# A change to a kernel

A Trainium2 kernel in raw Bass. Each change is traced through the code before it is run; then its result is given, and at the end why.

## The inputs

From the reference program:

~~~python
D_MODEL = 2048
BATCH = 1
SEQ = 256
DEPTH = 1
D_MIX = D_MODEL
CONV_WIDTH = D_MIX // 4
CONV_GROUPS = 4
CONV_GROUP_DIM = CONV_WIDTH // CONV_GROUPS
CONV_K = 3
ATTN_HEAD_DIM = 64
ATTN_HEADS = (D_MIX // 4) // ATTN_HEAD_DIM
ATTN_KV_HEADS = 2
ATTN_WIDTH = ATTN_HEADS * ATTN_HEAD_DIM
ATTN_KV_WIDTH = ATTN_KV_HEADS * ATTN_HEAD_DIM
WINDOW = 128
ATTN_BLOCK = 128
GDN_HEAD_DIM = 128
GDN_WIDTH = D_MIX - CONV_WIDTH - ATTN_WIDTH
GDN_HEADS = GDN_WIDTH // GDN_HEAD_DIM
GDN_CONV_K = 4
GDN_CHUNK = 64
D_FF = 4 * D_MODEL
EPS = 1e-6
IN_SPLITS = (CONV_WIDTH, CONV_WIDTH, CONV_WIDTH,
             ATTN_WIDTH, ATTN_KV_WIDTH, ATTN_KV_WIDTH,
             GDN_WIDTH, GDN_WIDTH, GDN_WIDTH, GDN_WIDTH,
             GDN_HEADS, GDN_HEADS)
D_IN = sum(IN_SPLITS)
kernel_name = "hybrid_parallel_heads_conv_swa_gdn"
_drawn_inputs = setup_inputs
def setup_inputs(seed: int = 0) -> dict:
    key = jax.random.key(seed)
    ks = jax.random.split(key, 18)
    f32 = jnp.float32
    def nrm(k, shape, scale):
        return jax.random.normal(k, shape, f32) * scale
    def gain(k, shape):
        return 1.0 + 0.05 * jax.random.normal(k, shape, f32)
    dt = jnp.exp(jax.random.uniform(ks[12], (DEPTH, GDN_HEADS), f32, math.log(1e-3), math.log(1e-1)))
    return {
        "x": nrm(ks[0], (BATCH, SEQ, D_MODEL), 1.0),
        "norm1_g": gain(ks[1], (DEPTH, D_MODEL)),
        "w_in": nrm(ks[2], (DEPTH, D_MODEL, D_IN), D_MODEL ** -0.5),
        "conv_w": nrm(ks[3], (DEPTH, CONV_K, CONV_WIDTH), CONV_K ** -0.5),
        "conv_out_g": gain(ks[4], (DEPTH, CONV_WIDTH)),
        "q_norm_g": gain(ks[5], (DEPTH, ATTN_HEAD_DIM)),
        "k_norm_g": gain(ks[6], (DEPTH, ATTN_HEAD_DIM)),
        "attn_sinks": nrm(ks[7], (DEPTH, ATTN_HEADS), 1.0),
        "attn_out_g": gain(ks[8], (DEPTH, ATTN_WIDTH)),
        "gdn_conv_w": nrm(ks[9], (DEPTH, GDN_CONV_K, 3 * GDN_WIDTH), GDN_CONV_K ** -0.5),
        "gdn_A_log": jnp.log(jax.random.uniform(ks[10], (DEPTH, GDN_HEADS), f32, 1.0, 16.0)),
        "gdn_dt_bias": dt + jnp.log(-jnp.expm1(-dt)),
        "gdn_norm_g": gain(ks[11], (DEPTH, GDN_HEAD_DIM)),
        "w_out": nrm(ks[13], (DEPTH, D_MIX, D_MODEL), D_MIX ** -0.5),
        "norm2_g": gain(ks[14], (DEPTH, D_MODEL)),
        "w_up": nrm(ks[15], (DEPTH, D_MODEL, D_FF), D_MODEL ** -0.5),
        "w_down": nrm(ks[16], (DEPTH, D_FF, D_MODEL), D_FF ** -0.5),
    }
def setup_inputs(seed=0):
    import zlib
    import numpy as np
    out = dict(_drawn_inputs(seed))
    spreads = {}
    factors = {'conv_out_g': 2.78, 'attn_sinks': 64.0, 'attn_out_g': 2.87, 'gdn_norm_g': 2.981}
    for name, (base, spread) in spreads.items():
        noise = np.random.default_rng([zlib.crc32(name.encode()), seed]).standard_normal(out[name].shape)
        drawn = base * np.exp(spread * noise) if base else spread * noise
        out[name] = __import__('jax').numpy.asarray(drawn.astype(out[name].dtype))
    for name, factor in factors.items():
        out[name] = (out[name] * factor).astype(out[name].dtype)
    return out
~~~

## The kernel

This version passes the check below. Parts that the changes do not touch are left out, as marked.

~~~python
from contextlib import ExitStack
from math import log
import concourse.bass as bass
from concourse import mybir
F32 = mybir.dt.float32
F32R = mybir.dt.float32r
ALU = mybir.AluOpType
ACT = mybir.ActivationFunctionType
AX_X = mybir.AxisListType.X
P = 128
EPS = 1e-6
NEG = -1e30
LOWEST = -3e38
LN_EXP = "natural_log_exp_and_others"
SILU = "silu_and_others"
def build(nc, x, norm1_g, w_in, conv_w, conv_out_g, q_norm_g, k_norm_g, attn_sinks, attn_out_g,
          gdn_conv_w, gdn_A_log, gdn_dt_bias, gdn_norm_g, w_out, norm2_g, w_up, w_down, out):
    S, D = x.shape[1], x.shape[2]
    FF = w_up.shape[2]
    MT = S // P
    KT = D // P
    NB = 512
    CT = NB // P
    KPC = 2
    CPB = KT // KPC
    RING = 4
    AHEAD = 3
    assert S == 256 and D == 2048 and FF % NB == 0 and MT == 2
    CONV_W = D // 4
    HA, DA = attn_sinks.shape[1], q_norm_g.shape[1]
    KV = 2
    HG, DG = gdn_A_log.shape[1], gdn_norm_g.shape[1]
    GDN_W = HG * DG
    assert DG == P and 2 * DA == P and HG == 8 and HA == 8 and CONV_W == NB and HA * DA == NB
    AT_Q = 3 * CONV_W
    AT_K = AT_Q + HA * DA
    KVW = 2 * KV * DA
    GD_Q = AT_K + KVW
    GD_K, GD_V, GD_Z = GD_Q + GDN_W, GD_Q + 2 * GDN_W, GD_Q + 3 * GDN_W
    GD_B = GD_Q + 4 * GDN_W
    BA = 2 * HG
    BLOCKS = [("kv", AT_K), ("aq", AT_Q),
# ... lines 43 to 46 left out
    NBLK = len(BLOCKS)
    AT_KV, AT_AQ, AT_CC, AT_CX, AT_CB, AT_Z = 0, 1, 8, 9, 10, 11
    QUADS = [1, 0, 2, 3]
    CPG = CT // KPC
    NCB = D // NB
    C_OUT = NBLK * CPB
    C_MLP = C_OUT + len(QUADS) * NCB * CPG
    C_LAST_QUAD = C_MLP - NCB * CPG
    FB = FF // NB
    C_LOOP = C_MLP + CPB
    PER = CPB + NCB * CPG
    TURNS = FB - 1
    C_LAST = C_LOOP + PER * TURNS
    CHUNKS = C_LAST + NCB * CPG
    G_MLP = len(QUADS) * NCB
    assert PER % RING == 0 and C_LOOP % RING == 0
    A_KV = CPB + 1
    A_Q = 2 * CPB
    A_HEADS = A_Q + 4
    A_STEPS = 8
    A_NORM = A_HEADS + KV * A_STEPS
    GDN_START = [5 * CPB + 6, 5 * CPB + 6 + 29]
    SILU_AT = [5 * CPB + 2, 8 * CPB + 2]
    LEVELS = 7
    def after(b):
        return CPB * (b + 1)
    with ExitStack() as ctx:
        def sb(name, shape, dt=F32):
            return ctx.enter_context(nc.sbuf_tensor(name, shape, dt))
        def sem(name):
            return ctx.enter_context(nc.semaphore(name))
        raw = sb("raw", [P, RING, KPC, NB])
        w_hi = sb("w_hi", [P, RING, KPC, NB], F32R)
        w_lo = sb("w_lo", [P, RING, KPC, NB], F32R)
        x_sb = sb("x_sb", [P, MT, D])
        h_hi = sb("h_hi", [P, KT, S], F32R)
        h_lo = sb("h_lo", [P, KT, S], F32R)
# ... lines 84 to 89 left out
        buf = [sb(f"buf{i}", [P, 2 * NB]) for i in range(4)]
        buf += [x_sb[:, i // 2, (i % 2) * 2 * NB:(i % 2 + 1) * 2 * NB] for i in range(4)]
        half = [sb(f"half{i}", [P, NB]) for i in range(6)]
        ident = sb("ident", [P, P])
# ... lines 94 to 114 left out
        rstd = sb("rstd", [P, MT])
        ba = sb("ba", [P, MT, BA])
        sc = [sb(f"sc{i}", [P, HG, MT]) for i in range(12)]
        e_alog = sb("e_alog", [P, HG])
        beta = sb("beta", [P, HG, MT])
        gate = sb("gate", [P, HG, MT])
        gcum = sb("gcum", [P, HG, MT])
        kdecay = sb("kdecay", [P, HG])
        kdiff = sb("kdiff", [P, HG])
        mx, mxs, nmx, esi, es, den, dsum, rden = (sb(n, [P, 8]) for n in (
            "mx", "mxs", "nmx", "esi", "es", "den", "dsum", "rden"))
        main = ctx.enter_context(nc.psum_tensor("main", [P, 2, MT, NB], F32))
        side = ctx.enter_context(nc.psum_tensor("side", [P, 4, NB], F32))
        N1, N2, CW, CO, AO, GN, QG, KG = KT + 23, 0, KT, KT + 12, KT + 16, KT + 20, KT + 21, KT + 22
        NROWS_B = KG + 1
        GC_TILES = 3 * GDN_W // P
        raw_loaded = [sem(f"raw_loaded{i}") for i in range(RING)]
        hi_ready, lo_ready, chunk_done = sem("hi_ready"), sem("lo_ready"), sem("chunk_done")
        x_loaded = [sem(f"x_loaded{i}") for i in range(NCB)]
        x_back, out_stored = sem("x_back"), sem("out_stored")
        rows_loaded, convw_loaded, heads_loaded = sem("rows_loaded"), sem("convw_loaded"), sem("heads_loaded")
        norm1_loaded = sem("norm1_loaded")
        const_step = sem("const_step")
        cols_turned, cols_ready = sem("cols_turned"), sem("cols_ready")
        ss_act, ss_dve, ssum_ready, rstd_ln, rstd_ready = (sem(n) for n in (
            "ss_act", "ss_dve", "ssum_ready", "rstd_ln", "rstd_ready"))
        h_turned, h_hi_ready, h_lo_ready = (sem(n) for n in ("h_turned", "h_hi_ready", "h_lo_ready"))
        blk_copied, blk_turned, pair_free, group_added = (sem(n) for n in (
            "blk_copied", "blk_turned", "pair_free", "group_added"))
        conv_first, conv_step, silu_done = sem("conv_first"), sem("conv_step"), sem("silu_done")
        gate_dve, gate_act, gate_pe = sem("gate_dve"), sem("gate_act"), sem("gate_pe")
        att_sq, att_sum, att_ln, att_rs, att_qk = (sem(n) for n in (
            "att_sq", "att_sum", "att_ln", "att_rs", "att_qk"))
        att_scores, att_sc, att_nm, att_exp, att_den, att_p = (sem(n) for n in (
            "att_scores", "att_sc", "att_nm", "att_exp", "att_den", "att_p"))
        att_pT, att_pT1, att_pT0, att_o, att_oe, att_on = (sem(n) for n in (
            "att_pT", "att_pT1", "att_pT0", "att_o", "att_oe", "att_on"))
        cm_a, cm_prod, cm_first, cm_step, cm_out, cm_sq, cm_sum, cm_ln, cm_rs, cm_on = (sem(n) for n in (
            "cm_a", "cm_prod", "cm_first", "cm_step", "cm_out", "cm_sq", "cm_sum", "cm_ln", "cm_rs", "cm_on"))
        z_silu, z_prod = sem("z_silu"), sem("z_prod")
        att_scaled = sem("att_scaled")
        ones_ready = sem("ones_ready")
        att_full, att_lo, cm_sqhi, cm_sqlo = (sem(n) for n in ("att_full", "att_lo", "cm_sqhi", "cm_sqlo"))
        mix_hi_ready, mix_lo_ready = sem("mix_hi_ready"), sem("mix_lo_ready")
        (gdn_sq, gdn_sqhi, gdn_sqlo, gdn_sum, gdn_ln, gdn_rs, gdn_kn, gdn_qn, gdn_grow, gdn_brow, gdn_rm, gdn_rm2,
         gdn_eg, gdn_dec, gdn_kb, gdn_vT, gdn_vb, gdn_kbe, gdn_gram, gdn_qk, gdn_AT, gdn_QKT, gdn_ktok,
         gdn_kdec, gdn_Ab, gdn_comb, gdn_combT, gdn_part0, gdn_inv, gdn_half, gdn_invT, gdn_turned, gdn_Al, gdn_Y, gdn_Ysb, gdn_upd, gdn_MT,
         gdn_v0ps, gdn_v0, gdn_Sps, gdn_S, gdn_o0, gdn_kSps, gdn_r1, gdn_v1ps, gdn_v1, gdn_o1ps, gdn_o1,
         gdn_osq, gdn_osqhi, gdn_osqlo, gdn_osum, gdn_oln, gdn_ors, gdn_on) = (sem("gdn_" + n) for n in (
            "sq", "sqhi", "sqlo", "sum", "ln", "rs", "kn", "qn", "grow", "brow", "rm", "rm2",
            "eg", "dec", "kb", "vT", "vb", "kbe", "gram", "qk", "AT", "QKT", "ktok",
            "kdec", "Ab", "comb", "combT", "part0", "inv", "half", "invT", "turned", "Al", "Y", "Ysb", "upd", "MT",
            "v0ps", "v0", "Sps", "S", "o0", "kSps", "r1", "v1ps", "v1", "o1ps", "o1",
            "osq", "osqhi", "osqlo", "osum", "oln", "ors", "on"))
        hid_relu, hid_turned, hid_sq, hid_hi, hid_lo = (sem(n) for n in (
            "hid_relu", "hid_turned", "hid_sq", "hid_hi", "hid_lo"))
        x_dram = x.rearrange("o (m p) d -> (o p) m d", p=P)
        out_dram = out.rearrange("o (m p) d -> (o p) m d", p=P)
        win_v = w_in.rearrange("o (t p) n -> (o p) t n", p=P)
# ... lines 174 to 176 left out
        def flat(t):
            return t.rearrange("p a b -> p (a b)")
        def pair_ps(i):
            return main[:, i].rearrange("p m n -> p (m n)")
        def side_ps(i):
            return side[:, 2 * i:2 * i + 2].rearrange("p m n -> p (m n)")
        def tiles(t, n):
            return t.rearrange("p (a b) -> p a b", a=n)
        def over(t, n):
            return t.unsqueeze(1).to_broadcast([P, n, t.shape[1]])
        def along(t, w):
            return t.unsqueeze(2).to_broadcast([P, t.shape[1], w])
# ... lines 189 to 193 left out
        p0 = tiles(half[0][:], 4)
        def turn_ps(which, j):
            if which == 0:
                return (side_ps(0), pair_ps(1), side_ps(1), side_ps(0))[j]
            return (side_ps(1), side_ps(0), side_ps(1), side_ps(1))[j]
        def turn_block_at(b):
            if b in (AT_KV, AT_AQ):
                return after(b) + 3
            return after(b) + (1 if b < AT_CC else 0)
        def turn_slot(n):
            return C_LAST_QUAD + CPG * n + CPG + (1 if n < NCB - 1 else 2)
        comb = buf[2][:, 0:NB]
        y_sb = buf[2][:, NB:2 * NB]
# ... lines 207 to 209 left out
        def part(l):
            return buf[1][:, (l % 2) * NB:(l % 2 + 1) * NB]
        def token_tile(t, m):
            return t.rearrange("p (h m t) -> p h m t", h=CT, m=MT)[:, :, m]
        def sq_parts(quad):
            quad_tiles = slice(CT * quad, CT * (quad + 1))
            return flat(mix_hi[:, quad_tiles]), flat(mix_lo[:, quad_tiles])
        def block_ps(b):
            return side_ps(0) if b == NBLK - 1 else pair_ps(b % 2)
        def tap(b, k, t):
            first = {"gq": 0, "gk": HG, "gv": 2 * HG}[BLOCKS[b][0]]
            return k * GC_TILES + first + CT * ((b - 2) // 3) + t
        def raw_value(c):
            return 16 * (c // RING + 1) + 16 * min(c // RING + 1, CPB // RING)
        block = ctx.enter_context(nc.Block())
        @block.sync
        def _(sp):
            def load(c, slot, src):
                if c is not None:
                    sp.wait_ge(lo_ready, c)
                sp.dma_start(raw[:, slot], src).then_inc(raw_loaded[slot], 16)
            for c in range(C_OUT):
                b, k = c // CPB, c % CPB
                kind, col = BLOCKS[b]
                rows = slice(KPC * k, KPC * (k + 1))
                if c < NCB:
                    sp.dma_start(x_sb[:, :, c * NB:(c + 1) * NB],
                                 x_dram[:, :, c * NB:(c + 1) * NB]).then_inc(x_loaded[c], 16)
                free = c - RING + 1 if c >= RING else None
                if kind == "kv":
                    if free is not None:
                        sp.wait_ge(lo_ready, free)
                    sp.dma_start(raw[:, c % RING, :, 0:KVW],
                                 win_v[:, rows, col:col + KVW]).then_inc(raw_loaded[c % RING], 16)
                    sp.dma_start(raw[:, c % RING, :, KVW:KVW + BA],
                                 win_v[:, rows, GD_B:GD_B + BA]).then_inc(raw_loaded[c % RING], 16)
                else:
                    load(free, c % RING, win_v[:, rows, col:col + NB])
            for c in range(C_OUT, C_MLP):
                g, k = (c - C_OUT) // CPG, (c - C_OUT) % CPG
                t = QUADS[g // NCB] * CT + k * KPC
                n = g % NCB
                load(c - RING + 1, c % RING, wout_v[:, t:t + KPC, n * NB:(n + 1) * NB])
            for c in range(C_MLP, C_LOOP):
                k = c - C_MLP
                load(c - RING + 1, c % RING, wup_v[:, KPC * k:KPC * (k + 1), 0:NB])
            with sp.Fori(0, TURNS) as it:
                for s in range(PER):
                    free = it * PER + (C_LOOP + s - RING + 1)
                    if s < CPB:
                        src = wup_v[:, KPC * s:KPC * (s + 1), bass.ds(it * NB + NB, NB)]
                    else:
                        n, k = (s - CPB) // CPG, (s - CPB) % CPG
                        src = wdn_v[:, bass.ds(it * CT + k * KPC, KPC), n * NB:(n + 1) * NB]
                    load(free, s % RING, src)
            for c in range(C_LAST, CHUNKS):
                n, k = (c - C_LAST) // CPG, (c - C_LAST) % CPG
                t = (FB - 1) * CT + k * KPC
                load(c - RING + 1, c % RING, wdn_v[:, t:t + KPC, n * NB:(n + 1) * NB])
            for n in range(NCB - 1):
                sp.wait_ge(group_added, G_MLP + NCB * (FB - 1) + n + 1)
                sp.dma_start(out_dram[:, :, n * NB:(n + 1) * NB],
                             x_sb[:, :, n * NB:(n + 1) * NB]).then_inc(out_stored, 16)
            for m in range(MT):
                sp.wait_ge(group_added, G_MLP + NCB * FB + m)
                sp.dma_start(out_dram[:, m, D - NB:D], x_sb[:, m, D - NB:D]).then_inc(out_stored, 16)
            sp.wait_ge(out_stored, 16 * (NCB - 1 + MT))
        N_BASE = 15
        N_CONST = N_BASE + 5 * LEVELS + 3 * (LEVELS - 1)
        @block.gpsimd
        def _(pool):
            steps = [0]
            def step(ins):
                steps[0] += 1
                ins.then_inc(const_step, 1)
                pool.wait_ge(const_step, steps[0])
            def where(t, base, pattern, mult, fill, op=ALU.is_ge):
                step(pool.affine_select(out=t, in_=t, compare_op=op, fill=fill, base=base,
                                        pattern=pattern, channel_multiplier=mult))
            step(pool.memset(ident[:], 1.0))
            where(ident[:], 0, [[-1, P]], 1, 0.0, ALU.is_equal)
            step(pool.memset(eps_col[:], EPS))
            for row, v in ((N2, norm2_g), (CO, conv_out_g), (AO, attn_out_g), (GN, gdn_norm_g)):
                n = v.shape[1] // P
# ... lines 294 to 300 left out
            for i, v in enumerate((gdn_A_log, gdn_dt_bias, attn_sinks)):
                pool.dma_start(heads_bc[:, i], v[0].partition_broadcast(P)).then_inc(heads_loaded, 16)
            step(pool.memset(q_scale[:], -0.5 * log(DG)))
            step(pool.memset(ones[:], 1.0))
            step(pool.memset(upper[:], 1.0))
            where(upper[:], 0, [[1, P]], -1, 0.0)
            step(pool.memset(upper_add[:], 0.0))
            where(upper_add[:], 0, [[1, P]], -1, NEG)
            step(pool.memset(pair_ones[:], 0.0))
# ... lines 310 to 314 left out
            for l in range(LEVELS):
# ... lines 316 to 319 left out
                for j in range(2):
                    first = (1 - j) * w
                    where(blocks[:, :, j, :], -first, [[-2 * w, n], [0, w]], 1, 0.0)
                    where(blocks[:, :, j, :], first + w - 1, [[2 * w, n], [0, w]], -1, 0.0)
            for l in range(1, LEVELS):
                w = 2 ** l
                n = P // (2 * w)
                step(pool.memset(halves[:, l - 1], 1.0))
                blocks = halves[:, l - 1].rearrange("p (n h w) -> p n h w", h=2, w=w)
                where(blocks[:, :, 0, :], 0, [[-2 * w, n], [-1, w]], 1, 0.0)
                where(blocks[:, :, 1, :], w, [[2 * w, n], [1, w]], -1, 0.0)
            def square_of(dst, src, out_sem):
                pool.tensor_tensor(dst, src, src, ALU.mult).then_inc(out_sem, 1)
            def squares_of_keys_and_queries(b):
                if b == 0:
                    pool.wait_ge(att_on, 1)
                    pool.wait_ge(att_scores, KV)
                else:
                    pool.wait_ge(gdn_Y, 6 * b)
                for n in range(2):
                    pool.wait_ge(silu_done, 3 * b + n + 1)
                    square_of((buf[4], buf[0][:])[n], flat(qkv[b][n][:]), gdn_sq)
# ... lines 342 to 344 left out
            for b in range(2):
# ... lines 346 to 348 left out
                if b == 0:
                    pool.wait_ge(att_scores, KV)
                    pool.wait_ge(att_o, KV)
                else:
                    pool.wait_ge(gdn_Y, 6 * b)
                pool.wait_ge(gdn_rm, b + 1)
# ... lines 355 to 359 left out
                for l in range(1, LEVELS):
                    if b == 1 and l == LEVELS - 1:
                        pool.wait_ge(cm_out, 1)
                        square_of(flat(fm_a[:]), flat(fm_b[:]), cm_sq)
# ... lines 364 to 374 left out
        @block.scalar
        def _(act):
            def hi(loaded, slot, n=NB, used=None):
                act.wait_ge(raw_loaded[slot], loaded)
                if used is not None:
                    act.wait_ge(chunk_done, used)
                act.activation(w_hi[:, slot, :, 0:n], raw[:, slot, :, 0:n], ACT.Copy).then_inc(hi_ready, 1)
            def hi_of(c):
                if c < CHUNKS:
                    hi(raw_value(c), c % RING, KVW + BA if c < CPB else NB, c - RING + 1 if c >= RING else None)
            def inverse_root(ps, tmp, scale, waited, value, ln_sem, out_sem, bias=0.0):
                act.wait_ge(waited, value)
                act.activation(tmp, ps, ACT.Ln, scale=scale, bias=eps_col[:, 0:1]).then_inc(ln_sem, 1)
                act.wait_ge(ln_sem, value)
                act.activation(tmp, tmp, ACT.Exp, scale=-0.5, bias=bias).then_inc(out_sem, 1)
            def square(which, n):
                q = which * NCB + n
                if which == 0:
                    act.wait_ge(x_loaded[n], 16)
                else:
                    act.wait_ge(group_added, G_MLP - NCB + n + 1)
                if q > 0:
                    act.wait_ge(ss_act, q)
                act.activation(fm_a[:, 0:2].rearrange("p a b -> p (a b)"), x_sb[:, 0, n * NB:(n + 1) * NB],
                               ACT.Square, accum_out=ss[:, 0, n:n + 1]).then_inc(ss_act, 1)
            def scale_of_tokens(which):
                act.wait_ge(ssum_ready, which + 1)
                act.activation(rstd[:], ssum[:], ACT.Ln, scale=1.0 / D, bias=eps_col[:, 0:1]).then_inc(rstd_ln, 1)
                act.wait_ge(rstd_ln, which + 1)
                act.activation(rstd[:], rstd[:], ACT.Exp, scale=-0.5).then_inc(rstd_ready, 1)
            def piece(which, j):
                act.wait_ge(h_turned, which * NCB + j + 1)
                ps = turn_ps(which, j)
                for t in range(CT):
                    k = CT * j + t
                    g = (N2 if which else N1) + k
                    last = act.activation(h_hi[:, k], ps[:, t * S:(t + 1) * S], ACT.Copy, scale=cols_b[:, g:g + 1])
                    if t % KPC == KPC - 1:
                        last.then_inc(h_hi_ready, 1)
            def mixed(order, first, src, gain, waited, value):
                act.wait_ge(waited, value)
                if gain is None:
                    act.activation(mix_hi[:, first:first + CT], src[:], ACT.Copy).then_inc(mix_hi_ready, 1)
                    return
                for t in range(CT):
                    last = act.activation(mix_hi[:, first + t], src[:, t], ACT.Copy,
                                          scale=cols_b[:, gain + t:gain + t + 1])
                last.then_inc(mix_hi_ready, 1)
            def copy_block(b):
                act.wait_ge(chunk_done, after(b))
                if b == 0:
                    act.wait_ge(rstd_ready, 1)
                for m in range(MT):
                    ps, scale = main[:, b % 2, m], rstd[:, m:m + 1]
                    if b == AT_KV:
                        keys = ps[:, 0:KV * DA].rearrange("p (k d) -> p k d", d=DA)
# ... lines 431 to 434 left out
                        last = act.activation(ba[:, m], ps[:, KVW:KVW + BA], ACT.Copy, scale=scale)
                    else:
                        last = act.activation(tok[:, m], ps, ACT.Copy, scale=scale)
                last.then_inc(blk_copied, 1)
            def side_work(c):
# ... lines 440 to 442 left out
                for n in range(NCB):
                    if c == C_LAST_QUAD + CPG * n + CPG - 1:
                        square(1, n)
                    if c == turn_slot(n) + 1:
# ... lines 447 to 560 left out
                if c == GDN_START[1] + 27:
                    act.wait_ge(gdn_o1ps, 2)
                    act.wait_ge(gdn_r1, 2)
                    act.dma_start(x_sb[:], x_dram).then_inc(x_back, 16)
            def gdn(i, s):
                k_t, q_t, v_t = qkv[i]
# ... lines 567 to 620 left out
            def relu(value):
                act.wait_ge(chunk_done, value)
                for m in range(MT):
                    last = act.activation(tok[:, m], side[:, m], ACT.Relu, scale=rstd[:, m:m + 1])
                last.then_inc(hid_relu, 1)
            def square_hidden(value):
                act.wait_ge(hid_turned, value)
                act.activation(flat(fm_a[:]), side_ps(1), ACT.Square).then_inc(hid_sq, 1)
            def hidden_hi(value):
                act.wait_ge(hid_sq, value)
                act.activation(mix_hi[:, 0:CT], fm_a[:], ACT.Copy).then_inc(hid_hi, 1)
            relu(C_LOOP)
            square_hidden(1)
            def turn(it, last=False):
                for s in range(PER):
                    c = C_LOOP + s + AHEAD
                    hi(it * (16 * PER // RING) + raw_value(c), c % RING, NB, it * PER + (c - RING + 1))
                    if s == 0:
                        hidden_hi(it + 1)
                    if s == CPB:
                        relu(it * PER + (C_LOOP + CPB))
                    if s == CPB + 4:
                        act.wait_ge(hid_lo, it + 1)
                        square_hidden(it + 2)
                    if last and s == CPB + 5:
                        act.wait_ge(hid_sq, FB)
                        act.activation(mix_hi[:, CT:2 * CT], fm_a[:], ACT.Copy).then_inc(hid_hi, 1)
            with act.Fori(0, TURNS - 1) as it:
                turn(it)
            turn(TURNS - 1, last=True)
            for c in range(C_LAST, CHUNKS):
                hi_of(c + AHEAD)
        @block.vector
        def _(dve):
            def lo(ready, slot, n=NB):
                dve.wait_ge(hi_ready, ready)
                dve.tensor_tensor(w_lo[:, slot, :, 0:n], raw[:, slot, :, 0:n],
                                  w_hi[:, slot, :, 0:n].bitcast(F32), ALU.subtract).then_inc(lo_ready, 1)
            def lo_of(c):
                if c < CHUNKS:
                    lo(c + 1, c % RING, KVW + BA if c < CPB else NB)
            def square(which, n):
                q = which * NCB + n
                if which == 0:
                    dve.wait_ge(x_loaded[n], 16)
                else:
                    dve.wait_ge(group_added, G_MLP - NCB + n + 1)
                if q > 0:
                    dve.wait_ge(ss_dve, q)
                cols = x_sb[:, 1, n * NB:(n + 1) * NB]
                dve.tensor_tensor_reduce(fm_a[:, 2:4].rearrange("p a b -> p (a b)"), cols, cols, 1.0, 0.0,
                                         ALU.mult, ALU.add, ss[:, 1, n:n + 1]).then_inc(ss_dve, 1)
            def sum_of_squares(which):
                dve.wait_ge(ss_act, NCB * (which + 1))
                dve.wait_ge(ss_dve, NCB * (which + 1))
                dve.tensor_reduce(ssum[:], ss[:], AX_X, ALU.add).then_inc(ssum_ready, 1)
            def piece(which, j):
                ps = turn_ps(which, j)
                for t in range(CT):
                    k = CT * j + t
                    if t % KPC == 0:
                        dve.wait_ge(h_hi_ready, which * CPB + k // KPC + 1)
                    g = (N2 if which else N1) + k
                    last = dve.scalar_tensor_tensor(h_lo[:, k], ps[:, t * S:(t + 1) * S], cols_b[:, g:g + 1],
                                                    h_hi[:, k].bitcast(F32), ALU.mult, ALU.subtract)
                    if t % KPC == KPC - 1:
                        last.then_inc(h_lo_ready, 1)
            def mixed(order, first, src, gain):
                dve.wait_ge(mix_hi_ready, order + 1)
                if gain is None:
                    dve.tensor_tensor(mix_lo[:, first:first + CT], src[:],
                                      mix_hi[:, first:first + CT].bitcast(F32), ALU.subtract).then_inc(mix_lo_ready, 1)
                    return
                for t in range(CT):
                    last = dve.scalar_tensor_tensor(mix_lo[:, first + t], src[:, t], cols_b[:, gain + t:gain + t + 1],
                                                    mix_hi[:, first + t].bitcast(F32), ALU.mult, ALU.subtract)
                last.then_inc(mix_lo_ready, 1)
            def add_group(done, pair, n):
                dve.wait_ge(chunk_done, done)
                cols = x_sb[:, :, n * NB:(n + 1) * NB]
                dve.tensor_tensor(cols, main[:, pair], cols, ALU.add).then_inc(group_added, 1)
            def add_group_of(c):
                g = (c - C_OUT) // CPG
                add_group(c + 1, (g + 1) % 2, g % NCB)
            gates = [0]
            def gate_op(ins):
                gates[0] += 1
                ins.then_inc(gate_dve, 1)
                dve.wait_ge(gate_dve, gates[0])
            def side_work(c):
                if C_OUT <= c < C_MLP and c % CPG == CPG - 1:
                    if c == C_OUT + CPG - 1:
                        dve.wait_ge(x_back, 16)
                    add_group_of(c)
                for n in range(NCB):
                    if c == C_LAST_QUAD + CPG * n + CPG - 1:
                        square(1, n)
                    if c == turn_slot(n) + 1:
# ... lines 719 to 887 left out
            def half_of_inverse(i, l):
                dve.wait_ge(gdn_inv, LEVELS * i + l)
                dve.tensor_tensor(tiles(inv_part, CT), tiles(inv, CT), over(halves[:, l - 1], CT),
                                  ALU.mult).then_inc(gdn_half, 1)
# ... lines 892 to 997 left out
            dve.wait_ge(cols_turned, 1)
            dve.tensor_copy(cols_b[:, N1:N1 + KT], main[:, 0, 0, 0:KT]).then_inc(cols_ready, 1)
            lo_of(0)
            for j in range(2):
# ... lines 1002 to 1015 left out
            def hidden_lo(value):
                dve.wait_ge(hid_hi, value)
                dve.tensor_tensor(mix_lo[:, 0:CT], fm_a[:], mix_hi[:, 0:CT].bitcast(F32),
                                  ALU.subtract).then_inc(hid_lo, 1)
            def turn(it, last=False):
                for s in range(PER):
                    lo(it * PER + (C_LOOP + s + AHEAD + 1), (s + AHEAD) % RING)
                    if s == 0:
                        hidden_lo(it + 1)
                    if s >= CPB and (s - CPB) % CPG == CPG - 1:
                        n = (s - CPB) // CPG
                        add_group(it * PER + (C_LOOP + s + 1), (G_MLP + n + 1) % 2, n)
                    if last and s == CPB + 6:
                        dve.wait_ge(hid_hi, FB)
                        dve.tensor_tensor(mix_lo[:, CT:2 * CT], fm_a[:], mix_hi[:, CT:2 * CT].bitcast(F32),
                                          ALU.subtract).then_inc(hid_lo, 1)
            with dve.Fori(0, TURNS - 1) as it:
                turn(it)
            turn(TURNS - 1, last=True)
            for c in range(C_LAST, CHUNKS):
                lo_of(c + AHEAD)
                n = (c - C_LAST) // CPG
                if (c - C_LAST) % CPG == CPG - 1 and n < NCB - 1:
                    add_group(c + 1, (G_MLP + n + 1) % 2, n)
            dve.wait_ge(chunk_done, CHUNKS)
            for m in range(MT):
                cols = x_sb[:, m, D - NB:D]
                dve.tensor_tensor(cols, main[:, (G_MLP + NCB) % 2, m], cols, ALU.add).then_inc(group_added, 1)
        @block.tensor
        def _(pe):
            def chunk(ready, slot, lhs, k, banks, n, first, last):
                hi_t, lo_t = lhs
                pe.wait_ge(lo_ready, ready)
                for j in range(KPC):
                    for m in range(MT):
                        a_hi = hi_t[:, k + j, m * P:(m + 1) * P]
                        a_lo = lo_t[:, k + j, m * P:(m + 1) * P]
                        w_h, w_l = w_hi[:, slot, j, 0:n], w_lo[:, slot, j, 0:n]
                        o = banks[:, m, 0:n]
                        end = last and j == KPC - 1
                        pe.matmul(o, a_hi, w_h, start=first and j == 0, stop=False)
                        pe.matmul(o, a_hi, w_l, start=False, stop=False)
                        ins = pe.matmul(o, a_lo, w_h, start=False, stop=end)
                ins.then_inc(chunk_done, 1)
            h_t, mix_t = (h_hi, h_lo), (mix_hi, mix_lo)
            def turn_piece(which, j):
                if which == 0:
                    pe.wait_ge(x_loaded[j], 16)
                    if j == 3:
                        pe.wait_ge(h_lo_ready, CPG)
                else:
                    pe.wait_ge(group_added, G_MLP - NCB + j + 1)
                    if j == 1:
                        pe.wait_ge(z_silu, 2)
                    if j > 1:
                        pe.wait_ge(h_lo_ready, CPB + CPG * (j - (j == 2)))
                ps = turn_ps(which, j)
                for t in range(CT):
                    for m in range(MT):
                        ins = pe.transpose(ps[:, t * S + m * P:t * S + (m + 1) * P],
                                           x_sb[:, m, (CT * j + t) * P:(CT * j + t + 1) * P], ident[:])
                ins.then_inc(h_turned, 1)
            def turn_block(b):
                if b in (AT_KV, AT_AQ):
                    pe.wait_ge(att_scaled, b + 1)
                else:
                    pe.wait_ge(blk_copied, b + 1)
                if b == NBLK - 1:
                    pe.wait_ge(gdn_o1, 2)
                ps = block_ps(b)
                if b == AT_KV:
                    for k in range(KV):
                        for m in range(MT):
                            ins = pe.transpose(ps[:, k * S + m * P:k * S + (m + 1) * P],
                                               tok[:, m, k * P:(k + 1) * P], ident[:])
                else:
                    for t in range(CT):
                        for m in range(MT):
                            ins = pe.transpose(ps[:, t * S + m * P:t * S + (m + 1) * P],
                                               tok[:, m, t * P:(t + 1) * P], ident[:])
                ins.then_inc(blk_turned, 1)
            def split_sums(ps, weights, hi_part, lo_part):
                for j in range(2):
                    cols = slice(j * NB, (j + 1) * NB)
                    pe.matmul(ps[:, cols], weights[:], hi_part[:, cols],
                              start=True, stop=False)
                    ins = pe.matmul(ps[:, cols], weights[:], lo_part[:, cols],
                                    start=False, stop=True)
                return ins
            def side_work(c):
# ... lines 1106 to 1113 left out
                if c == 6:
                    pe.wait_ge(h_lo_ready, 3 * CPG)
                    pe.wait_ge(rows_loaded, 16 * 9)
                    pe.transpose(side[:, 3, 0:NROWS_B], rows_b[0:NROWS_B, :],
# ... lines 1118 to 1126 left out
                for kv in range(KV):
                    a = A_HEADS + A_STEPS * kv
                    q_fm = tiles(buf[0][:], CT)
                    if c == a:
                        pe.wait_ge(att_qk, 2)
                        if kv == 0:
                            pe.wait_ge(gate_dve, 14)
                        else:
                            pe.wait_ge(att_oe, kv)
                        for u in range(4):
# ... lines 1137 to 1173 left out
            def gdn(i, s):
                k_t, q_t, v_t = qkv[i]
                units = [(h, m) for h in range(CT) for m in range(MT)]
                def unit(t, h, m):
                    return t[:, (2 * h + m) * P:(2 * h + m + 1) * P]
                def head(t, h):
                    return t[:, h * P:(h + 1) * P]
                def turn_inverse():
                    for h in range(CT):
                        ins = pe.transpose(head(side[:, 1], h), head(inv, h), ident[:])
                    ins.then_inc(gdn_invT, 1)
                def column(t, h, m):
                    return t[:, 4 * i + h, m:m + 1].to_broadcast([P, P])
# ... lines 1187 to 1285 left out
                if s == 26:
                    pe.wait_ge(gdn_v1, i + 1)
                    for h in range(CT):
                        pe.matmul(head(side[:, 1], h), head(half[5], h), head(half[2], h), start=True, stop=False)
                        ins = pe.matmul(head(side[:, 1], h), head(half[4], h), unit(buf[5], h, 1),
                                        start=False, stop=True)
                    ins.then_inc(gdn_o1ps, 1)
                if s == 28:
# ... lines 1294 to 1297 left out
            pe.wait_ge(norm1_loaded, 16)
            pe.transpose(main[:, 0, 0, 0:KT], rows_n, ident[0:KT, 0:KT]).then_inc(cols_turned, 1)
            turn_piece(0, 1)
            pe.wait_ge(cols_ready, 1)
            for c in range(C_OUT):
                b, k = c // CPB, c % CPB
                if k == 0 and b >= 2:
                    pe.wait_ge(pair_free, b - 1)
                if b == 0:
                    pe.wait_ge(h_lo_ready, k + 1)
                n = KVW + BA if b == AT_KV else NB
                chunk(c + 1, c % RING, h_t, k * KPC, main[:, b % 2], n, k == 0, k == CPB - 1)
                side_work(c)
            for c in range(C_OUT, C_MLP):
                g, k = (c - C_OUT) // CPG, (c - C_OUT) % CPG
                if k == 0:
                    if g < 2:
                        pe.wait_ge(pair_free, NBLK - 1 + g)
                    else:
                        pe.wait_ge(group_added, g - 1)
                    if g % NCB == 0:
                        pe.wait_ge(mix_lo_ready, g // NCB + 1)
                chunk(c + 1, c % RING, mix_t, QUADS[g // NCB] * CT + k * KPC, main[:, (g + 1) % 2], NB,
                      k == 0, k == CPG - 1)
                side_work(c)
            def turn_hidden(value):
                pe.wait_ge(hid_relu, value)
                for t in range(CT):
                    for m in range(MT):
                        ins = pe.transpose(side_ps(1)[:, t * S + m * P:t * S + (m + 1) * P],
                                           tok[:, m, t * P:(t + 1) * P], ident[:])
                ins.then_inc(hid_turned, 1)
            for k in range(CPB):
                pe.wait_ge(h_lo_ready, CPB + max(k + 1, 2 * CPG))
                chunk(C_MLP + k + 1, (C_MLP + k) % RING, h_t, k * KPC, side[:, 0:2], NB, k == 0, k == CPB - 1)
                side_work(C_MLP + k)
            turn_hidden(1)
            with pe.Fori(0, TURNS) as it:
                pe.wait_ge(hid_relu, it + 1)
                for s in range(CPB):
                    chunk(it * PER + (C_LOOP + s + 1), s % RING, h_t, s * KPC, side[:, 0:2], NB,
                          s == 0, s == CPB - 1)
                pe.wait_ge(hid_lo, it + 1)
                for s in range(CPB, PER):
                    n, k = (s - CPB) // CPG, (s - CPB) % CPG
                    if k == 0:
                        pe.wait_ge(group_added, it * NCB + (G_MLP + n - 1))
                    chunk(it * PER + (C_LOOP + s + 1), s % RING, mix_t, k * KPC, main[:, (G_MLP + n + 1) % 2], NB,
                          k == 0, k == CPG - 1)
                    if s == CPB + 2:
                        turn_hidden(it + 2)
            pe.wait_ge(hid_lo, FB)
            for c in range(C_LAST, CHUNKS):
                n, k = (c - C_LAST) // CPG, (c - C_LAST) % CPG
                if k == 0:
                    pe.wait_ge(group_added, G_MLP + NCB * (FB - 1) + n - 1)
                chunk(c + 1, c % RING, mix_t, CT + k * KPC, main[:, (G_MLP + n + 1) % 2], NB, k == 0, k == CPG - 1)
_INS = ["x", "norm1_g", "w_in", "conv_w", "conv_out_g", "q_norm_g", "k_norm_g", "attn_sinks", "attn_out_g",
        "gdn_conv_w", "gdn_A_log", "gdn_dt_bias", "gdn_norm_g", "w_out", "norm2_g", "w_up", "w_down"]
def kernel(**inputs):
    import numpy as np
    import concourse.bacc as bacc
    from concourse.bass_utils import run_bass_kernel_spmd
    nc = bacc.Bacc("TRN2", target_bir_lowering=False, num_devices=1)
    arrays, args = {}, []
    for name in _INS:
        a = np.ascontiguousarray(inputs[name])
        arrays[f"in_{name}"] = a
        args.append(nc.dram_tensor(f"in_{name}", a.shape, mybir.dt.from_np(a.dtype), kind="ExternalInput").ap())
    args.append(nc.dram_tensor("out_0", inputs["x"].shape, F32, kind="ExternalOutput").ap())
    build(nc, *args)
    r = run_bass_kernel_spmd(nc, [arrays], core_ids=[0])
    return r.results[0]["out_0"]
~~~

## The check

Each version is built for the chip and then run in the instruction-level simulator with its race detector on. The run must end, and the outputs must be finite and agree with the reference within bounds. A version can fail by a data race, a semaphore race, a deadlock, NaN or inf, wrong values, a read of memory that it has not written, or a refusal by the build. The simulator fills memory that was never written with NaN and refuses most reads of bytes that still belong to an earlier tile. The race detector takes semaphore waits and drains, with what follows from them, as order. Queue order serves between TensorE's matmuls and transposes, except in the row-tile case below; on another engine it does not order a compute instruction's write after an earlier compute instruction's read, whatever the distance. It also counts as data races, when nothing orders them, two engines on one PSUM bank and 32-partition quadrant, reads included; two matmuls from different row tiles of one tiling mode into one bank and quadrant; and two Pool instructions in which different Q7 cores both read or both write the same 16 partitions, the cores being counted from each operand's start partition. A wait on an engine's compute instruction covers its earlier compute instructions. Most reads of SBUF or PSUM bytes last written under another tensor's name are refused, padding included.

## Change 1, to the kernel above

~~~diff
--- before.py
+++ after.py
@@ -232,7 +232,10 @@
                 b, k = c // CPB, c % CPB
                 kind, col = BLOCKS[b]
                 rows = slice(KPC * k, KPC * (k + 1))
-                if c < NCB:
+                if c == 0:
+                    for m in range(MT):
+                        sp.dma_start(x_sb[:, m, 0:NB], x_dram[:, m, 0:NB]).then_inc(x_loaded[0], 16)
+                elif c < NCB:
                     sp.dma_start(x_sb[:, :, c * NB:(c + 1) * NB],
                                  x_dram[:, :, c * NB:(c + 1) * NB]).then_inc(x_loaded[c], 16)
                 free = c - RING + 1 if c >= RING else None
@@ -390,7 +393,7 @@
             def square(which, n):
                 q = which * NCB + n
                 if which == 0:
-                    act.wait_ge(x_loaded[n], 16)
+                    act.wait_ge(x_loaded[n], 16 * MT if n == 0 else 16)
                 else:
                     act.wait_ge(group_added, G_MLP - NCB + n + 1)
                 if q > 0:
@@ -403,10 +406,11 @@
                 act.wait_ge(rstd_ln, which + 1)
                 act.activation(rstd[:], rstd[:], ACT.Exp, scale=-0.5).then_inc(rstd_ready, 1)
             def piece(which, j):
-                act.wait_ge(h_turned, which * NCB + j + 1)
                 ps = turn_ps(which, j)
                 for t in range(CT):
                     k = CT * j + t
+                    if t % KPC == 0:
+                        act.wait_ge(h_turned, which * CPB + k // KPC + 1)
                     g = (N2 if which else N1) + k
                     last = act.activation(h_hi[:, k], ps[:, t * S:(t + 1) * S], ACT.Copy, scale=cols_b[:, g:g + 1])
                     if t % KPC == KPC - 1:
@@ -662,7 +666,7 @@
             def square(which, n):
                 q = which * NCB + n
                 if which == 0:
-                    dve.wait_ge(x_loaded[n], 16)
+                    dve.wait_ge(x_loaded[n], 16 * MT if n == 0 else 16)
                 else:
                     dve.wait_ge(group_added, G_MLP - NCB + n + 1)
                 if q > 0:
@@ -1037,25 +1041,27 @@
                 n = (c - C_LAST) // CPG
                 if (c - C_LAST) % CPG == CPG - 1 and n < NCB - 1:
                     add_group(c + 1, (G_MLP + n + 1) % 2, n)
-            dve.wait_ge(chunk_done, CHUNKS)
             for m in range(MT):
+                dve.wait_ge(chunk_done, CHUNKS + m)
                 cols = x_sb[:, m, D - NB:D]
                 dve.tensor_tensor(cols, main[:, (G_MLP + NCB) % 2, m], cols, ALU.add).then_inc(group_added, 1)
         @block.tensor
         def _(pe):
-            def chunk(ready, slot, lhs, k, banks, n, first, last):
+            def chunk(ready, slot, lhs, k, banks, n, first, last, by_tile=False):
                 hi_t, lo_t = lhs
                 pe.wait_ge(lo_ready, ready)
-                for j in range(KPC):
-                    for m in range(MT):
-                        a_hi = hi_t[:, k + j, m * P:(m + 1) * P]
-                        a_lo = lo_t[:, k + j, m * P:(m + 1) * P]
-                        w_h, w_l = w_hi[:, slot, j, 0:n], w_lo[:, slot, j, 0:n]
-                        o = banks[:, m, 0:n]
-                        end = last and j == KPC - 1
-                        pe.matmul(o, a_hi, w_h, start=first and j == 0, stop=False)
-                        pe.matmul(o, a_hi, w_l, start=False, stop=False)
-                        ins = pe.matmul(o, a_lo, w_h, start=False, stop=end)
+                steps = [(j, m) for j in range(KPC) for m in range(MT)]
+                for j, m in sorted(steps, key=lambda step: step[1]) if by_tile else steps:
+                    a_hi = hi_t[:, k + j, m * P:(m + 1) * P]
+                    a_lo = lo_t[:, k + j, m * P:(m + 1) * P]
+                    w_h, w_l = w_hi[:, slot, j, 0:n], w_lo[:, slot, j, 0:n]
+                    o = banks[:, m, 0:n]
+                    end = last and j == KPC - 1
+                    pe.matmul(o, a_hi, w_h, start=first and j == 0, stop=False)
+                    pe.matmul(o, a_hi, w_l, start=False, stop=False)
+                    ins = pe.matmul(o, a_lo, w_h, start=False, stop=end)
+                    if by_tile and (j, m) == (KPC - 1, 0):
+                        ins.then_inc(chunk_done, 1)
                 ins.then_inc(chunk_done, 1)
             h_t, mix_t = (h_hi, h_lo), (mix_hi, mix_lo)
             def turn_piece(which, j):
@@ -1070,11 +1076,14 @@
                     if j > 1:
                         pe.wait_ge(h_lo_ready, CPB + CPG * (j - (j == 2)))
                 ps = turn_ps(which, j)
-                for t in range(CT):
-                    for m in range(MT):
+                for m in range(MT):
+                    if which == 0 and j == 0 and m > 0:
+                        pe.wait_ge(x_loaded[0], 16 * (m + 1))
+                    for t in range(CT):
                         ins = pe.transpose(ps[:, t * S + m * P:t * S + (m + 1) * P],
                                            x_sb[:, m, (CT * j + t) * P:(CT * j + t + 1) * P], ident[:])
-                ins.then_inc(h_turned, 1)
+                        if m == MT - 1 and t % KPC == KPC - 1:
+                            ins.then_inc(h_turned, 1)
             def turn_block(b):
                 if b in (AT_KV, AT_AQ):
                     pe.wait_ge(att_scaled, b + 1)
@@ -1351,7 +1360,8 @@
                 n, k = (c - C_LAST) // CPG, (c - C_LAST) % CPG
                 if k == 0:
                     pe.wait_ge(group_added, G_MLP + NCB * (FB - 1) + n - 1)
-                chunk(c + 1, c % RING, mix_t, CT + k * KPC, main[:, (G_MLP + n + 1) % 2], NB, k == 0, k == CPG - 1)
+                chunk(c + 1, c % RING, mix_t, CT + k * KPC, main[:, (G_MLP + n + 1) % 2], NB,
+                      k == 0, k == CPG - 1, by_tile=c == CHUNKS - 1)
 _INS = ["x", "norm1_g", "w_in", "conv_w", "conv_out_g", "q_norm_g", "k_norm_g", "attn_sinks", "attn_out_g",
         "gdn_conv_w", "gdn_A_log", "gdn_dt_bias", "gdn_norm_g", "w_out", "norm2_g", "w_up", "w_down"]
 def kernel(**inputs):
~~~

### Trace

1. The hunks in order.
 - sync: for c = 0 the load of `x_sb[:, :, 0:NB]` becomes two DMAs, m = 0 and m = 1, each adding 16 to `x_loaded[0]`.
 - scalar `square`: the wait for n = 0 goes from 16 to `16 * MT` = 32.
 - scalar `piece`: the single `h_turned` wait becomes one per KPC tiles, at `which * CPB + k // KPC + 1`.
 - vector `square`: as the scalar one, 32 for n = 0.
 - vector tail: the `chunk_done` wait moves into the loop, at `CHUNKS + m`.
 - tensor `chunk`: new argument `by_tile`, the order of (j, m), and an extra `chunk_done` increment.
 - tensor `turn_piece`: loops swap to m outer, a new wait `x_loaded[0] >= 16 * (m + 1)`, two `h_turned` increments per piece.
 - last chunk: `by_tile=c == CHUNKS - 1`.

2. The split load. Constants: S = 256, P = 128, MT = 2, KT = 16, KPC = 2, CPB = 8, CT = 4, CPG = 2, NCB = 4. Each new DMA moves `x_dram[:, m, 0:NB]`, [128, 512], into `x_sb[:, m, 0:NB]`; the shapes agree and the two halves together cover the old destination. Both are issued from SP with nothing between them: the loop body is `sp.dma_start(x_sb[:, m, 0:NB], x_dram[:, m, 0:NB]).then_inc(x_loaded[0], 16)`, with no `wait_ge` in it. Both are therefore in flight at once on one semaphore, which ends at 32.

3. The waits at 32. Can either `square` read early? `act.wait_ge(x_loaded[n], 16 * MT if n == 0 else 16)` and its vector twin need every increment of both DMAs. Only 32 meets them and 32 means both halves landed, so they close. For n = 1 to 3 a single DMA feeds each semaphore and 16 is its full count.

4. The PE wait. In `turn_piece(0, 0)` the first wait is the unchanged `pe.wait_ge(x_loaded[j], 16)`. At m = 0 the new wait is skipped, because of `m > 0`, and four transposes read `x_sb[:, 0, 0:512]`. At m = 1 `pe.wait_ge(x_loaded[0], 16 * (m + 1))` asks for 32. Before the change 16 was the whole total; now it is half of what two DMAs add.
 The question is whether 16 can be met without the m = 0 half having landed. The Trainium skill's DMA page says that a DMA's increments come from up to 16 engines that finish independently, that completion is not FIFO per issuing engine, and that two DMAs in flight on one semaphore can fill each other's count. So 10 increments from the first DMA and 6 from the second, or 16 from the second alone, satisfy the wait. The suspicion stands: nothing ties this 16 to the m = 0 DMA, and the transposes may read `x_sb[:, 0]` before its write ends.

5. Is there another edge that orders m = 0 before those transposes? The call `turn_piece(0, 0)` is in unprinted lines. The printed sequence is `norm1_loaded`, the transpose of `rows_n`, then `turn_piece(0, 1)`. The call has to exist: the new condition `which == 0 and j == 0` names it, and `piece(0, 0)` waits for `h_turned` 1 and 2. A wait earlier in the unseen lines cannot be ruled out by reading, but the printed wait for this buffer is the one at 16. `norm1_loaded` concerns another DMA, and `const_step` the Pool engine; neither says anything of `x_loaded[0]`. The two `square(_, 0)` waits at 32 sit on other engines.
 Compare other shared semaphores: the kv loads put two DMAs on `raw_loaded[slot]`, but `raw_value(c)` gives 16 · 1 + 16 · 1 = 32 for c = 0, the full count of both. `rows_loaded` is awaited at `16 * 9`, and `out_stored` at its full total. The new wait is a partial count on a semaphore with two DMAs in flight.

6. The `h_turned` counts. Per piece the increments come at m = 1, t = 1 and t = 3, two each, so pieces of one `which` give 8 = CPB. For piece j the waits are at k = 4j and 4j + 2: values 2j + 1 and 2j + 2; for `which` = 1 they are 9 + 2j and 10 + 2j. Piece (0, 0): 1, 2; piece (0, 3): 7, 8; piece (1, 3): 15, 16. Counts agree as long as the pieces are turned in order of j, which the old scheme also required.
 Does ACT read a bank that PE still writes? Tiles t = 0, 1 fill columns 0 to 511, exactly one bank; t = 2, 3 fill the next. After the increment at m = 1, t = 1 every write to the first bank is done, m = 0 included, since the skill's tensor page has matmuls complete in program order. The remaining PE writes, t = 2 and 3, go to the other bank. The vector `piece` follows `h_hi_ready`, counted per two tiles, so it too stays in the finished bank.

7. The last chunk. `sorted` is stable, so the order is (0,0), (1,0), (0,1), (1,1). In each bank the accumulation still starts with `start=first and j == 0`, but c = CHUNKS - 1 has k = CPG - 1 = 1, so `first` is false and it adds to chunk CHUNKS - 2. `end` falls at j = 1 for both tiles. The increment after (1, 0) brings `chunk_done` to CHUNKS, the closing one to CHUNKS + 1. DVE waits CHUNKS for m = 0 and CHUNKS + 1 for m = 1.
 While DVE reads `main[:, pair, 0]`, PE writes `main[:, pair, 1]`; each is 512 fp32 = 2 KiB, so a bank of its own. Other waits on `chunk_done` in the printed code reach at most CHUNKS, and `hi_of` and `lo_of` stop at `c < CHUNKS`. The value CHUNKS cannot be reached by anything but the (1, 0) increment, because PE issues them all in order.

8. The transposes in swapped order write the same addresses as before; none accumulates across tiles, so the order changes no value. For `which` = 1 the waits before the loops are unchanged. The result values of a run in which both loads land in issue order would be right, so the fault is one of ordering.

9. Weighing. The counts of `h_turned` and `chunk_done` hold and the banks are separate. The fault is `pe.wait_ge(x_loaded[0], 16)` with two unordered DMAs adding to that semaphore: different increments can meet it. It arises at the first transposes of the program. The detector could also name the unordered read of `x_sb[:, 0, 0:512]` as a data race, but the wait itself is the direct cause and comes first. The forecast is a failure by a semaphore race.

Verdict before the run: it fails with a semaphore race (chance of passing: 7 in 100).

### Result

The version failed with a semaphore race.

~~~text
SemaphoreRace: PE (I-2739) waits for semaphore $107 x_loaded0 >= 16, which can be met by SP (I-52) (incremented it to 16) and also by SP (I-53) (incremented it to 32): on hardware the wait may pass after either.
~~~

## Trying a fix

Step 4 found this fault: `$107 x_loaded0` is awaited by PE at 16, while I-52 (the m = 0 load) and I-53 (m = 1), both from SP, can each supply that count. Each half needs its own semaphore; both `square` waits at 32 then follow the half they read.

~~~diff
--- before.py
+++ after.py
@@ -131,5 +131,5 @@
         raw_loaded = [sem(f"raw_loaded{i}") for i in range(RING)]
         hi_ready, lo_ready, chunk_done = sem("hi_ready"), sem("lo_ready"), sem("chunk_done")
-        x_loaded = [sem(f"x_loaded{i}") for i in range(NCB)]
+        x_loaded = [sem(f"x_loaded{i}") for i in range(NCB + 1)]
         x_back, out_stored = sem("x_back"), sem("out_stored")
         rows_loaded, convw_loaded, heads_loaded = sem("rows_loaded"), sem("convw_loaded"), sem("heads_loaded")
@@ -235,5 +235,5 @@
                 if c == 0:
                     for m in range(MT):
-                        sp.dma_start(x_sb[:, m, 0:NB], x_dram[:, m, 0:NB]).then_inc(x_loaded[0], 16)
+                        sp.dma_start(x_sb[:, m, 0:NB], x_dram[:, m, 0:NB]).then_inc(x_loaded[m * NCB], 16)
                 elif c < NCB:
                     sp.dma_start(x_sb[:, :, c * NB:(c + 1) * NB],
@@ -394,5 +394,5 @@
                 q = which * NCB + n
                 if which == 0:
-                    act.wait_ge(x_loaded[n], 16 * MT if n == 0 else 16)
+                    act.wait_ge(x_loaded[n], 16)
                 else:
                     act.wait_ge(group_added, G_MLP - NCB + n + 1)
@@ -667,5 +667,5 @@
                 q = which * NCB + n
                 if which == 0:
-                    dve.wait_ge(x_loaded[n], 16 * MT if n == 0 else 16)
+                    dve.wait_ge(x_loaded[n if n > 0 else NCB], 16)
                 else:
                     dve.wait_ge(group_added, G_MLP - NCB + n + 1)
@@ -1079,5 +1079,5 @@
                 for m in range(MT):
                     if which == 0 and j == 0 and m > 0:
-                        pe.wait_ge(x_loaded[0], 16 * (m + 1))
+                        pe.wait_ge(x_loaded[m * NCB], 16)
                     for t in range(CT):
                         ins = pe.transpose(ps[:, t * S + m * P:t * S + (m + 1) * P],
~~~

Each `x_loaded` semaphore now has one DMA and is awaited at its full 16. PE waits for entry 0 before the m = 0 transposes and entry `NCB` before m = 1; scalar `square` reads only m = 0, vector `square` only m = 1. One more semaphore is needed: the printed code makes about 135, and `$107` for the eighth leaves room below 256. A left-out wait on `h_turned` with an old count could still surface, though the trace's counts agree. Chance of passing: 88 in 100.

The patched version passed the check.

The run confirms that one load per semaphore, awaited at its full 16, closes the race in the simulator. A PE wait for the full 32 before the m = 0 transposes, on one shared semaphore, would also have closed it, but those transposes would then wait for both halves. It also shows that the extra semaphore still builds, which the forecast could only estimate. The patch cures the fault and gives up neither the split load nor the finer counts. It tested all hunks together, so none is proven alone.

## Why change 1 failed

The deciding rule, which the message applies, is that a wait for at least a count races with an increment that it did not count when that increment can help to meet it in place of a counted one and is ordered neither after the wait nor after the increments that it counted. The increment of I-53 is ordered after neither here; the DMA page gives the ground. Before the change a single DMA fed `x_loaded[0]`, so 16 was its full count and covered both halves.

A chip could be harmed, by that page: the transposes could read part of the m = 0 tile before it lands. No chip run is shown.

The trace in hindsight. The deciding step was 4.

Step 5 slips where it says "The new wait is a partial count". The partial wait is the unchanged one at 16, as step 4 has it; the new wait asks for the full 32.

Step 5 left open an earlier wait in the unprinted lines around `turn_piece(0, 0)`; the message settles that none protects this one. The passing run also clears, for the simulator, the doubled `h_turned` counts of step 6 and the by-tile tail of step 7.

To carry over. When one DMA is split into several on the same semaphore, compare each remaining wait with the new total: while the DMAs are unordered, a wait for part of it names no particular DMA. A reader that needs one part first then needs a semaphore for that part, or the other DMA must be ordered after the wait or after the first DMA's increments.
